# A change to a kernel

A Trainium2 kernel in raw Bass. Each change is traced through the code before it is run; then its result is given, and at the end why.

## The inputs

From the reference program:

~~~python
D_MODEL = 1024
BATCH = 1
SEQ = 1024
DEPTH = 1
GRID_W = 64
CTX_LEN = 256
HEAD_DIM = 64
A_HEADS = 8
A_KV_HEADS = 2
A_WINDOW = 128
A_BLOCK = 128
B_HEADS = 8
NA_MAX_KH = 8
NA_KW = 16
NA_ROW_BLOCK = 2
A_WIDTH = A_HEADS * HEAD_DIM
A_KV_WIDTH = A_KV_HEADS * HEAD_DIM
B_WIDTH = B_HEADS * HEAD_DIM
MIX_WIDTH = A_WIDTH + B_WIDTH
IN_COLS = A_WIDTH + 2 * A_KV_WIDTH + 3 * B_WIDTH
FFN_HIDDEN = -(-8 * D_MODEL // (3 * 256)) * 256
N_MOD = 6
ROPE_BASE = 10000.0
EPS = 1e-6
CHUNK = 64
D_MIX = D_MODEL
D_A = D_MIX // 2
D_B = D_MIX - D_A
A_HEADS_2 = 4
A_HEAD_DIM = D_A // A_HEADS_2
B_HEADS_2 = 4
B_DK = D_B // 2
B_DV = D_B
B_HEAD_K = B_DK // B_HEADS_2
B_HEAD_V = B_DV // B_HEADS_2
B_GATE_RANK = 16
B_GATE_TAU = 16.0
D_FF = 4 * D_MODEL
D_IN = 2 * D_A + 2 * B_DK + 2 * B_DV + B_GATE_RANK
_drawn_inputs = setup_inputs
def setup_inputs(seed=0):
    out = dict(first_inputs(seed))
    for name, value in second_inputs(seed + 1).items():
        if name != "x":
            out[name + "_2"] = value
    return out
def setup_inputs(seed=0):
    import zlib
    import numpy as np
    out = dict(_drawn_inputs(seed))
    spreads = {}
    factors = {'norm1_g': 4.218,
     'qn_a': 8.0,
     'kn_a': 8.0,
     'sink_a': 8.0,
     'qn_b': 8.0,
     'kn_b': 8.0,
     'rpb_b': 8.0,
     'on_a': 3.521,
     'on_b': 3.519,
     'norm2_g': 2.826,
     'gmlp_ln_g_2': 19.262,
     'gmlp_ln_b_2': 45.446,
     'gla_out_g_2': 10.122,
     'gmlp_bs_2': 8.0,
     'gmlp_out_g_2': 6.361,
     'post_mix_g_2': 2.957,
     'pre_ff_g_2': 2.773,
     'post_ff_g_2': 3.1}
    for name, (base, spread) in spreads.items():
        noise = np.random.default_rng([zlib.crc32(name.encode()), seed]).standard_normal(out[name].shape)
        drawn = base * np.exp(spread * noise) if base else spread * noise
        out[name] = __import__('jax').numpy.asarray(drawn.astype(out[name].dtype))
    for name, factor in factors.items():
        out[name] = (out[name] * factor).astype(out[name].dtype)
    return out
~~~

## The kernel

This version passes the check below. Parts that the changes do not touch are left out, as marked.

~~~python
from contextlib import ExitStack
import numpy as np
import concourse.bass as bass
from concourse import mybir
F32 = mybir.dt.float32
F32R = mybir.dt.float32r
ALU = mybir.AluOpType
ACT = mybir.ActivationFunctionType
AX_X = mybir.AxisListType.X
ds = bass.ds
P = 128
D = 1024
S = 1024
# ... lines 14 to 22 left out
PN = 256
# ... lines 24 to 28 left out
PAIRS = 4
# ... lines 30 to 38 left out
def program(nc, t, out):
# ... lines 40 to 53 left out
    ident = fixed("ident", [P])
# ... lines 55 to 104 left out
    probs_s = at("probs", [2, 8 + CTX + NI * GRID], F32, ring)
    masked_s = at("masked", [2, 8 + CTX + NI * GRID], F32, ring + 6720)
    probs, masked = probs_s[:, :, 8:], masked_s[:, :, 8:]
    prob_t = [at("prob_t0", [2, 7 * P], F32, ring + 13440), at("prob_t1", [2, 7 * P], F32, xnr)]
# ... lines 109 to 116 left out
    q_t = at("q_t", [2, 2, 4 * P], F32R, ht + 51200)
# ... lines 118 to 131 left out
    with ctx:
        ps = ctx.enter_context(nc.psum_tensor("ps", [P, 8, 512], F32))
# ... lines 134 to 136 left out
        def early(name):
            early_sems.append(nc.alloc_semaphore(name=name))
            return early_sems[-1]
        consts_in = early("consts_in")
        vec_in, vec_turned, vec_ready, cols_done = early("vec_in"), early("vec_turned"), early("vec_ready"), early("cols_done")
        y_made, y_shared = early("y_made"), early("y_shared")
        modw_in = [early(f"modw_in{j}") for j in range(8)]
        ctx_landed = early("ctx_landed")
        x_in = [sem(f"x_in{j}") for j in range(NT)]
        cond_in, pe_consts_in = early("cond_in"), early("pe_consts_in")
        banks_clear = early("banks_clear")
        ready = sem("ready")
        cond_done = early("cond_done")
        part_done, part_evac, mod_done = early("part_done"), early("part_evac"), early("mod_done")
# ... lines 151 to 154 left out
        hsum_done, hms_done, hrs_done = early("hsum_done"), early("hms_done"), early("hrs_done")
        modb_in, neg_done = early("modb_in"), early("neg_done")
        hn_done, hg_done, roped = early("hn_done"), early("hg_done"), early("roped")
        skewed, pad_done, bias_in = early("skewed"), early("pad_done"), early("bias_in")
        mod2_landed, modx_part, modx_row, modx_stored = (early(x) for x in ("mod2_landed", "modx_part", "modx_row", "modx_stored"))
        kt_tr, kt_hi, kt_lo = early("kt_tr"), early("kt_hi"), early("kt_lo")
        band_in = early("band_in")
# ... lines 162 to 170 stand in the diff
        T_C, T_X, T_O, T_Z, T_M = 0, 2, 10, 18, 26
        def panel_of(w, col):
            return w[0].rearrange("(k p) n -> p k n", p=P)[:, :, col:col + PN] if isinstance(col, int) else \
                w[0].rearrange("(k p) n -> p k n", p=P)[:, :, ds(col, PN)]
        def stage_up():
            return stage[:, :].rearrange("p (k n) -> p k n", k=KT)
        CTX_COLS = [512, 1280, 1536, 1792, 2048]
        done = ExitStack()
        block = done.enter_context(nc.Block())
        def load_weights(sp, p, source, dst=None):
            if isinstance(p, int) and p in SECOND:
                if p > 1:
                    sp.wait_ge(w_lo_done, p - 1)
                sp.dma_start(stage_2[:, :].rearrange("p (k n) -> p k n", k=KT), source).then_inc(w_landed_2, 16)
                return
            if isinstance(p, int) and p - 1 in SECOND:
                sp.wait_ge(w_lo_done, p - 1)
            elif not isinstance(p, int) or p > 0:
                sp.wait_ge(w_lo_done, p)
            sp.dma_start(stage_up() if dst is None else dst, source).then_inc(w_landed, 16)
# ... lines 191 to 231 left out
        def norm_tile(pool, j, before, width, groups=1):
            cols = slice(groups * j, groups * j + groups)
# ... lines 234 to 236 left out
            pool.tensor_scalar(msq[:, cols], sumsq[:, cols], 1.0 / width, EPS, ALU.mult, ALU.add).then_inc(ms_done, 1)
# ... lines 238 to 240 left out
            pool.tensor_tensor(rstd[:, cols], msq[:, cols], neg_half[:, cols], ALU.pow).then_inc(rs_done, 1)
        def sum_tile(act, j, before, source):
# ... lines 243 to 246 left out
            act.activation(junk[:, :], source, ACT.Square, accum_out=sumsq[:, j:j + 1]).then_inc(ss_done, 1)
        def scale_tile(dve, j, b, before, source, gain):
# ... lines 249 to 258 left out
        def turn_tile(pe, j, b, before, bank0=4, step=2):
# ... lines 260 to 268 left out
        def turned_hi(act, j, b, before, bank0=4, at=0, step=2):
            act.wait_ge(tr_done, before + 1)
            act.wait_ge(tr_done, before + j + 1)
            act.activation(tile_cols(ht_hi, j + at), turned(b, bank0, step), ACT.Copy).then_inc(th_done, 1)
        def turned_lo(dve, j, b, before, bank0=4, at=0, step=2):
            dve.wait_ge(th_done, before + j + 1)
            dve.tensor_tensor(tile_cols(ht_lo, j + at), turned(b, bank0, step), tile_cols(ht_hi, j + at).bitcast(F32), ALU.subtract).then_inc(tl_done, 1)
        def norms_pool(pool, n, before, width, groups=1):
# ... lines 277 to 294 left out
        def pair_modulated(dve, i):
            dve.wait_ge(tr_done, 2 * i + 2)
            for k in range(vector_share(i)):
                dst, source, gain, shift = pair_column(i, k)
                done_y = dve.tensor_scalar(dst, source, gain, shift, ALU.mult, ALU.add)
            done_y.then_inc(y_made, 1)
        def pair_shared(act, i):
# ... lines 302 to 306 left out
            for k in range(vector_share(i), KT):
                dst, source, gain, shift = pair_column(i, k)
# ... lines 309 to 312 left out
        def pair_hi(act, i, at):
            act.wait_ge(y_made, i + 1)
            act.wait_ge(y_shared, i + 1)
            for b in range(2):
                act.activation(tile_cols(ht_hi, at + b), pair_rows(i, b), ACT.Copy).then_inc(th_done, 1)
        def pair_lo(dve, i, at):
            for b in range(2):
                dve.wait_ge(th_done, 2 * i + b + 1)
                dve.tensor_tensor(tile_cols(ht_lo, at + b), pair_rows(i, b), tile_cols(ht_hi, at + b).bitcast(F32), ALU.subtract).then_inc(tl_done, 1)
# ... lines 322 to 327 left out
        def split_hi(act, p, slot, used=None):
# ... lines 329 to 333 left out
            act.activation(w_hi[:, slot, :], staged(p)[:, :], ACT.Copy).then_inc(w_hi_done, 1)
        def split_lo(dve, p, slot):
            dve.wait_ge(w_hi_done, p + 1)
            dve.tensor_tensor(w_lo[:, slot, :], staged(p)[:, :], w_hi[:, slot, :].bitcast(F32), ALU.subtract).then_inc(w_lo_done, 1)
        def rows_pe(pe, p, slot, tiles, tiles_before, d0, lag=4, at=0, bank_of=None, weights=None):
# ... lines 339 to 373 left out
        def heads_act(act, panel, p_next, tiles, t0, d0, sq0, bank0=0):
# ... lines 375 to 377 left out
            for j, b in each_tile(act, tiles):
# ... lines 379 to 381 left out
                if kind == "v":
                    act.activation(row_tile(v_nat, t0 + j, col, PN), bank, ACT.Copy).then_inc(dense_evac, 1)
# ... lines 384 to 403 left out
        def heads_scale(dve, panel, tiles, t0, n):
            rows = head_rows(panel, tiles, t0)
            dve.wait_ge(hrs_done, n + 1)
            dve.tensor_tensor(rows, rows, bcast(hrs[:, 0:tiles, 0:panel[2] // HD], 3, HD), ALU.mult).then_inc(hn_done, 1)
        def heads_dve(dve, panel, before, p_next, tiles, t0, d0, sq0, n, mods=None):
            if p_next is not None:
                split_lo(dve, p_next, p_next % 2)
            if before is not None:
                heads_scale(dve, before, tiles, t0, n - 1)
            kind, col, width, gain, _ = panel
            for j in range(tiles):
# ... lines 415 to 421 left out
                if mods is not None and j >= 4:
                    mods(j)
        pool_steps = [0]
        def pool_heads(pool, panel, tiles, t0, n, sums):
            pool_roots(pool, panel, tiles, n, sums)
            pool_gains(pool, panel, tiles, t0, n)
        def pool_roots(pool, panel, tiles, n, sums):
# ... lines 429 to 432 left out
            pool.tensor_scalar(hms[:, 0:tiles, 0:H], hsum[:, 0:tiles, 0:H], 1.0 / HD, EPS, ALU.mult, ALU.add).then_inc(hms_done, 1)
# ... lines 434 to 436 left out
            half = neg_half[:, 0:tiles * H].rearrange("p (t h) -> p t h", h=H)
            pool.tensor_tensor(hrs[:, 0:tiles, 0:H], hms[:, 0:tiles, 0:H], half, ALU.pow).then_inc(hrs_done, 1)
        def pool_gains(pool, panel, tiles, t0, n):
            kind, col, width, gain, turn = panel
            H = width // HD
            rows = head_rows(panel, tiles, t0)
# ... lines 443 to 445 left out
            pool.tensor_tensor(rows, rows, bcast(bcast(head_gain[:, gain, :], 1, tiles), 2, H), ALU.mult).then_inc(hg_done, 1)
            if not turn:
                return
            for g in range(0, tiles, 4):
# ... lines 450 to 454 left out
                part = rows[:, g:g + 4]
                out4 = rot[:, :, 0:width].rearrange("p t (h d) -> p t h d", d=HD)
                for half in range(2):
                    for pos in range(2):
                        a, b = half * 32 + pos * 16, half * 32 + (1 - pos) * 16
                        pool.tensor_tensor(out4[:, :, :, a:a + 16], part[:, :, :, b:b + 16],
                                           bcast(rope[:, 1, g:g + 4, a:a + 16], 2, H), ALU.mult).then_inc(roped, 1)
                pool.wait_ge(roped, pool_steps[0] + 4)
                pool.tensor_tensor(part, part, bcast(rope[:, 0, g:g + 4, :], 2, H), ALU.mult).then_inc(roped, 1)
                pool.wait_ge(roped, pool_steps[0] + 5)
                pool.tensor_tensor(part, part, out4, ALU.add).then_inc(roped, 1)
# ... lines 466 to 476 left out
            dve.wait_ge(modx_part, KT * (h + 1))
            dve.wait_ge(modb_in, 64 * (h + 1))
            for g in range(4):
                one = slice(32 * g, 32 * g + 1)
                dve.tensor_tensor(mod_row[one, :], ps[one, 4 + h, :], mod_row[one, :], ALU.add).then_inc(modx_row, 1)
        def turned_keys(j):
# ... lines 483 to 489 stand in the diff
                if j >= 3:
                    pe.wait_ge(kt_lo, j - 2)
                for h in range(5):
                    col = A_KV + P * h if h < 4 else 0
                    mm = pe.transpose(ps[:, 2 * (j % 3) + h // 4, (h % 4) * P:(h % 4 + 1) * P], k_nat[:, j, col:col + P], ident[:, :])
# ... lines 495 to 506 stand in the diff
                                  ALU.subtract).then_inc(kt_lo, 1)
        def pool_x(pool):
            for q, panel in enumerate(X_PANELS[:7]):
                pool_heads(pool, panel, NT, 0, 3 + q, 6 + NT * (q + 1))
        C_AT = NT - NC
        def pool_c(pool):
# ... lines 513 to 529 left out
        def c_evict(act, s, j):
# ... lines 531 to 533 left out
            if kind == "v":
                act.activation(row_tile(v_nat, NT + j, col, PN), bank, ACT.Copy).then_inc(dense_evac, 1)
                return
            if width < PN:
                act.activation(row_tile(v_nat, NT + j, 0, A_KV), bank[:, A_KV:PN], ACT.Copy)
            act.activation(row_tile(k_nat, NT + j, col, width), bank[:, 0:width], ACT.Copy)
# ... lines 540 to 579 left out
                split_lo(dve, s + 1, (s + 1) % 2)
                c_sum(dve, s, 0)
                if s:
                    pair_modulated(dve, s)
                    pair_lo(dve, s, 2 * s - 2)
                c_sum(dve, s, 1)
        A, B = 0, 1
# ... lines 587 to 594 stand in the diff
                return first, P * (last - first + 1), first - (n - 1)
            if n < 2:
                return 0, 8 * GRID, 7 - 2 * n - 1
            if n >= 6:
                return 4, 8 * GRID, 8 - 2 * n + 7 - 1
            return n - 2, NI * GRID, None
        def chunks(ph, n):
            first, width, _ = local(ph, n)
            return [(NT, P), (NT + 1, P)] + [(first + c, min(P, width - c * P)) for c in range((width + P - 1) // P)]
        def joined(ph, n):
            return ph == A or 2 <= n < 6
        def following(ph, i, n):
            if n + 1 < NB:
                return ph, i, n + 1
            if isinstance(i, int) and i == PAIRS - 1:
                return (B, 0, 0) if ph == A else None
            return ph, i + 1, 0
        def preceding(ph, i, n):
            if n:
                return ph, i, n - 1
# ... lines 615 to 624 stand in the diff
            rows = slice(HD * j, HD * j + HD)
            if ph == A:
                return kt[rows, 4, part, a:a + width]
# ... lines 628 to 647 stand in the diff
            else:
                pe.wait_ge(min_done, 2 * u)
            if ph == A:
                parts = [(0, CTX, S, CTX), (1, 0, first * P, width)]
            else:
                parts = [(0, 0, S, CTX), (0, CTX, first * P, 256), (1, 0, first * P + 256, width - 256)]
            for bank, at0, a, w in parts:
                for m, (x, y) in enumerate(((0, 0), (0, 1), (1, 0))):
                    for j in range(2):
# ... lines 657 to 665 stand in the diff
                pe.wait_ge(pb_evac, u)
            for c, (_, rows) in enumerate(chunks(ph, n)):
                mm = pe.transpose(ps[0:rows, 4 + c // 4, (c % 4) * P:(c % 4 + 1) * P], probs[:, j, c * P:c * P + rows], ident[:, :])
            mm.then_inc(pt_done, 1)
        def pe_values(pe, ph, i, n):
# ... lines 671 to 676 stand in the diff
            for c, (tile, rows) in enumerate(every):
                for j in range(2):
                    col = HD * j if ph == A else A_KV + P * i + HD * j
                    mm = pe.matmul(ps[HD * j:HD * j + HD, 7, 0:P], v_nat[0:rows, tile, col:col + HD],
                                   prob_t[n % 2][0:rows, j, c * P:(c + 1) * P], start=(c == 0), stop=(c == len(every) - 1))
            mm.then_inc(pv_done, 1)
        def pe_turn_o(pe, ph, i, n):
            pe.wait_ge(ot_evac, unit(ph, i, n) + 1)
            pe.transpose(ps[:, 7, P:2 * P], o_t[:, :], ident[:, :]).then_inc(on_done, 1)
        def attention_pe(pe):
            pe_scores(pe, A, 0, 0)
            for ph in (A, B):
                def pair(i, ph=ph):
                    for n in range(NB):
# ... lines 691 to 702 stand in the diff
                    pair(i)
        def each_pair(eng, pair):
            pair(0)
# ... lines 706 to 717 stand in the diff
            act.wait_ge(min_done, 2 * u + j + 1)
            if not isinstance(u, int) or u > 0:
                act.wait_ge(pt_done, 2 * u - 1 + j)
            low = small[:, j, 2:3]
# ... lines 722 to 728 stand in the diff
            u = unit(ph, i, n)
# ... lines 730 to 736 stand in the diff
            act.wait_ge(pv_done, u + 1)
            if not isinstance(u, int) or u > 0:
                act.wait_ge(on_done, u)
            act.activation(o_t[:, :], ps[:, 7, 0:P], ACT.Copy).then_inc(ot_evac, 1)
        def attention_act(act):
            act_exp(act, A, 0, 0, 0)
            act_exp(act, A, 0, 0, 1)
            for ph in (A, B):
# ... lines 745 to 758 stand in the diff
                            if i == PAIRS - 1:
                                if n == 0:
                                    sum_a(act, NT - 1)
                                if 1 <= n < 5:
                                    quarter_act(act, n - 1)
                                if n >= 2:
# ... lines 765 to 773 stand in the diff
            dve.wait_ge(s_done, u + 1)
            if not isinstance(u, int) or u > 0:
                dve.wait_ge(exp_done, 2 * u - 1 + j)
            if ph == A and n == 0:
                head = ds(i + 4 * j, 1)
                dve.tensor_copy(small[:, j, 3:4], neg_sink[:, head])
# ... lines 780 to 782 left out
            if ph == B:
                dve.wait_ge(tab_done, 4 * (i + 1) if joined(ph, n) else 4 * i + 2)
            if not isinstance(i, int):
                dve.memset(small[:, j, 5:6], 0.0)
            if joined(ph, n):
                dve.wait_ge(band_in, 16) if ph == A else dve.wait_ge(bias_in, 32)
                if ph == A:
# ... lines 790 to 798 left out
                dve.wait_ge(bias_in, 32)
                scores, start, out = both[:, CTX:CTX + width], small[:, j, 0:1], masked[:, j, CTX:CTX + width]
                table = edge[:, j, at0:at0 + 8, :].rearrange("p a n -> p (a n)")
            dve.tensor_tensor_reduce(out, scores, table, 1.0, start, ALU.add, ALU.min, small[:, j, 2:3]).then_inc(min_done, 1)
        def dve_p(dve, ph, i, n):
            u = unit(ph, i, n)
# ... lines 805 to 811 stand in the diff
            dve.wait_ge(exp_done, 2 * u + 2)
            if not isinstance(u, int) or u > 0:
                dve.wait_ge(dn_step, u)
            if not isinstance(u, int) or u > 1:
                dve.wait_ge(on_evac, u - 1)
            dve.reciprocal(rden[:, n % 2, :], den[:, n % 2, :, 0]).then_inc(dn_step, 1)
        def dve_on(dve, ph, i, n):
            u = unit(ph, i, n)
            dve.wait_ge(on_done, u + 1)
            dve.wait_ge(dn_step, u + 1)
            dve.tensor_tensor(pair_cols(ph, i, n).rearrange("p (h d) -> p h d", d=HD), ps[:, 7, P:2 * P].rearrange("p (h d) -> p h d", d=HD),
                              bcast(rden[:, n % 2, :], 2, HD), ALU.mult).then_inc(on_evac, 1)
        def dve_edge(dve, i, j):
# ... lines 825 to 830 left out
            dve.scalar_tensor_tensor(out=edge[:, j, :, :], in0=windows, scalar=-1.0, in1=bcast(col_mask[:, :], 1, NE),
                                     op0=ALU.mult, op1=ALU.add).then_inc(tab_done, 1)
        def dve_inner(dve, i, j):
            dve.wait_ge(tab_done, 4 * i + 2 + j)
            dve.tensor_tensor(inner[:, j, CTX:].rearrange("p (r c) -> p r c", c=GRID), edge[:, j, 2:2 + NI, :], bcast(row_mask[:, :], 2, GRID),
                              ALU.add).then_inc(tab_done, 1)
        def attention_dve(dve):
            dve.memset(inner[:, :, 0:CTX], 0.0)
            dve_min(dve, A, 0, 0, 0)
            dve_min(dve, A, 0, 0, 1)
            for ph in (A, B):
                def pair(i, ph=ph):
                    for n in range(NB):
                        ahead, behind = following(ph, i, n), preceding(ph, i, n)
# ... lines 845 to 859 stand in the diff
                                dve_edge(dve, heads, 0)
                                dve_edge(dve, heads, 1)
                            if n == NB - 1:
                                dve_inner(dve, heads, 0)
                        if ph == B and n == 0:
                            dve_inner(dve, i, 1)
                        if ph == B and isinstance(i, int) and i == PAIRS - 1 and 2 <= n < 6:
                            quarter_dve(dve, n - 2)
                each_pair(dve, pair)
        def sync_attention(sp):
# ... lines 870 to 885 left out
            sp.wait_ge(tab_done, 4 * (PAIRS - 1) + 2)
            for j, name in enumerate(("on_a", "on_b")):
                sp.dma_start(on_ab[:, j * AW:(j + 1) * AW], t[name][0].partition_broadcast(P)).then_inc(on_in, 16)
# ... lines 889 to 892 left out
        def quarter_act(act, q):
            act.wait_ge(out_landed, 16)
            done_hi = act.activation(quarter(out_hi0, q), quarter(out_raw, q), ACT.Copy)
            done_hi.then_inc(w_hi_done if q == 3 else quarter_hi, 1)
        def quarter_dve(dve, q):
# ... lines 898 to 901 left out
            low = dve.tensor_tensor(quarter(out_lo0, q), quarter(out_raw, q), quarter(out_hi0, q).bitcast(F32), ALU.subtract)
            if q == 3:
                low.then_inc(w_lo_done, 1)
        def sum_a(act, j):
            if j == 0:
                act.wait_ge(on_evac, 32)
# ... lines 908 to 912 left out
        def out_scale(dve, j):
            dve.wait_ge(rs_done, T_O + j + 1)
            dve.wait_ge(tr_done, T_O + j - 1)
            dst, root = out_row[j % 2], [rstd[:, 2 * j + g:2 * j + g + 1] for g in range(2)]
            for kv in range(2):
                dve.scalar_tensor_tensor(out=dst[:, kv * PN:(kv + 1) * PN].rearrange("p (i d) -> p i d", d=HD),
                                         in0=q_nat[:, j, 0:AW].rearrange("p (i j d) -> p i j d", j=2, d=HD)[:, :, kv, :], scalar=root[0],
                                         in1=on_ab[:, kv * PN:(kv + 1) * PN].rearrange("p (i d) -> p i d", d=HD),
                                         op0=ALU.mult, op1=ALU.mult)
            dve.scalar_tensor_tensor(out=dst[:, AW:D], in0=q_nat[:, j, AW:D], scalar=root[1], in1=on_ab[:, AW:D],
                                     op0=ALU.mult, op1=ALU.mult).then_inc(xn_done, 1)
        def out_turn(pe, j):
# ... lines 925 to 927 left out
            for k in range(KT):
                mm = pe.transpose(ps[:, b + k // 4, (k % 4) * P:(k % 4 + 1) * P], out_row[j % 2][:, k * P:(k + 1) * P], ident[:, :])
# ... lines 930 to 952 left out
        def _(sp):
            sp.dma_start(cond[:, 0, :], t["c"][0].rearrange("(p k) -> p k", k=KT)).then_inc(cond_in, 16)
            sp.dma_start(cond[:, 1, :], t["c_ctx"].rearrange("(p k) -> p k", k=KT)).then_inc(cond_in, 16)
            sp.dma_start(ident[:, :], t["k_ident"]).then_inc(pe_consts_in, 16)
# ... lines 957 to 995 left out
        def _(pe):
# ... lines 997 to 1000 left out
            pe.transpose(ps[:, 3, 0:24], vec_rows[0:24, :], ident[0:24, 0:24]).then_inc(vec_turned, 1)
# ... lines 1002 to 1024 left out
        def _(act):
# ... lines 1026 to 1036 left out
            for j in range(NT):
                act.wait_ge(dense_done, D_X + NT * 8 + j + 1)
                act.activation(v_nat[:, j, X_PANELS[8][1]:X_PANELS[8][1] + PN], ps[:, j % 4, 0:PN], ACT.Copy).then_inc(dense_evac, 1)
# ... lines 1040 to 1099 left out
        def seven(tag, n, kinds, w_up, w_down, rows_at, t_at, act_at, s_at, side_at, tiny_at, first=None):
# ... lines 1101 to 1159 left out
            def late_block(part, g, j):
                cols = slice(j * P, (j + 1) * P)
# ... lines 1162 to 1178 left out
            def square_row(act, j, source):
                if j:
                    act.wait_ge(f.sq, f0.sq + j)
                act.activation(junk[:, :], source, ACT.Square, accum_out=sq_sum[:, j:j + 1]).then_inc(f.sq, 1)
# ... lines 1183 to 1195 left out
            def turn_block(pe, g, j):
# ... lines 1197 to 1203 left out
                source = (half(4 + j, 1), half(j, 0), half(4 + j, 0), half(4 + j, 1), half(j, 1))[g]
# ... lines 1205 to 1207 left out
            def row_hi(act, j):
                act.wait_ge(f.turned, f0.turned + j + 1)
                act.activation(tile_cols(ht_hi, j), turned(j % 2), ACT.Copy).then_inc(f.hi7, 1)
            def row_lo(dve, j):
                dve.wait_ge(f.hi7, f0.hi7 + j + 1)
                dve.tensor_tensor(tile_cols(ht_lo, j), turned(j % 2), tile_cols(ht_hi, j).bitcast(F32), ALU.subtract).then_inc(f.lo7, 1)
            def block_hi(act, g, j):
                act.wait_ge(f.turned, f0.turned + 4 + 4 * g + j + 1)
                act.activation(late_block(0, g, j), bank_late(4 * g + j), ACT.Copy).then_inc(f.hi7, 1)
            def block_lo(dve, g, j):
                dve.wait_ge(f.hi7, f0.hi7 + 4 + 4 * g + j + 1)
                dve.tensor_tensor(late_block(1, g, j), bank_late(4 * g + j), late_block(0, g, j).bitcast(F32), ALU.subtract).then_inc(f.lo7, 1)
            def mix_first(dve, j):
# ... lines 1221 to 1223 left out
                dve.tensor_tensor(a, c, a, ALU.subtract).then_inc(f.mixed, 1)
                dve.wait_ge(f.mixed, f0.mixed + 2 * j + 1)
                dve.tensor_tensor(c, d, c, ALU.subtract).then_inc(f.mixed, 1)
            def mix_second(pool, j):
# ... lines 1228 to 1230 left out
                pool.tensor_tensor(d, d, a, ALU.subtract).then_inc(f.mixed, 1)
            def mix_third(pool, j):
                b, d = half(j, 1), half(4 + j, 1)
                pool.wait_ge(f.mixed, f0.mixed + 12 + j)
                pool.tensor_tensor(b, b, d, ALU.subtract).then_inc(f.mixed, 1)
# ... lines 1236 to 1247 left out
            def weight_hi(act, q, b):
# ... lines 1249 to 1254 left out
                act.activation(w7_hi[w_at(q, b)][:, :, :], w_source(q, b), ACT.Copy).then_inc(f.w_hi, 1)
            def weight_lo(dve, q, b):
                dve.wait_ge(f.w_hi, f0.w_hi + place_of(q, b) + 1)
                dve.tensor_tensor(w7_lo[w_at(q, b)][:, :, :], w_source(q, b), w7_hi[w_at(q, b)][:, :, :].bitcast(F32), ALU.subtract).then_inc(f.w_lo, 1)
# ... lines 1259 to 1313 left out
            def keep(act, q):
# ... lines 1315 to 1317 left out
                act.activation(c1[:, :], bank(q, P1), ACT.Copy).then_inc(f.kept, 1)
# ... lines 1319 to 1340 left out
            def silu_of(act, c, i):
                part = parts(2 * c)[(0, 2, 3, 1)[i]]
                act.wait_ge(f.joined, f0.joined + 14 * c + READY[i])
                act.activation(part, part, ACT.Silu).then_inc(f.silu_done, 1)
            def square_of(act, c, i):
                part = parts(c)[(0, 2, 3, 1)[i]]
                act.wait_ge(f.joined, f0.joined + 7 * c + READY[i])
                act.activation(part, part, ACT.Relu).then_inc(f.silu_done, 1)
                act.wait_ge(f.silu_done, f0.silu_done + 4 * c + i + 1)
                act.activation(part, part, ACT.Square).then_inc(f.acted, 1)
            def gated_of(dve, c, i):
                place = (0, 2, 3, 1)[i]
                part = parts(2 * c + 1)[place]
                dve.wait_ge(f.joined, f0.joined + 14 * c + 7 + READY[i])
                dve.wait_ge(f.silu_done, f0.silu_done + 4 * c + i + 1)
                dve.tensor_tensor(part, gate[:, place, :], part, ALU.mult).then_inc(f.acted, 1)
# ... lines 1357 to 1423 left out
            B = [at(f"{tag}_b{i}", [512], F32, x) for i, x in enumerate(side_at)]
# ... lines 1425 to 1470 left out
            def step_act(act, s):
# ... lines 1472 to 1477 left out
                act.activation(a_hi[r][:, :], a_raw[s % LOOK][:, :], ACT.Copy).then_inc(f.a2_hi, 1)
# ... lines 1479 to 1482 left out
                act.activation(b_hi[r][:, :], b_source(s)[:, :], ACT.Copy).then_inc(f.w2_hi, 1)
            def t_sum(dve, s):
                i, c = s // n, s % n
                if i in (1, 2, 4, 5):
# ... lines 1487 to 1492 left out
                    dve.tensor_tensor(dst[:, :], x[:, :], y[:, :], ALU.subtract).then_inc(f.t_sum, 1)
            def step_dve(dve, s):
# ... lines 1495 to 1498 left out
                dve.tensor_tensor(a_lo[r][:, :], a_raw[s % LOOK][:, :], a_hi[r][:, :].bitcast(F32), ALU.subtract).then_inc(f.a2_lo, 1)
                dve.wait_ge(f.w2_hi, f0.w2_hi + s + 1)
                dve.tensor_tensor(b_lo[r][:, :], b_source(s)[:, :], b_hi[r][:, :].bitcast(F32), ALU.subtract).then_inc(f.w2_lo, 1)
# ... lines 1502 to 1505 left out
            def tile_mm(pe, s, j, last):
                i, c, r = s // n, s % n, s % 4
                bank, cols = down_bank(i, j), slice(j * P, (j + 1) * P)
# ... lines 1509 to 1540 left out
            def copies_act(act, i):
# ... lines 1542 to 1545 left out
                for j in range(4):
                    act.wait_ge(f.bank_done, f0.bank_done + 4 * i + j + 1)
                    act.activation(y_part(j, 0) if i == 0 else y_part(4 + j, 1), down_bank(i, j), ACT.Copy).then_inc(f.y_copy, 1)
# ... lines 1549 to 1685 left out
        OUT_COL = [0, 1, 2, 3, 1, 0]
# ... lines 1687 to 1697 left out
        def out_split_hi(act, x):
# ... lines 1699 to 1701 left out
            act.activation(out_w(x)[0], OUT_STAGE[x][:, :], ACT.Copy).then_inc(w_hi_done, 1)
        def out_split_lo(dve, x):
            dve.wait_ge(w_hi_done, P_O + x + 1)
            dve.tensor_tensor(out_w(x)[1], OUT_STAGE[x][:, :], out_w(x)[0].bitcast(F32), ALU.subtract).then_inc(w_lo_done, 1)
# ... lines 1706 to 1754 left out
        def merge_pool(pool):
            def gained(h, i):
                x, first = OUT_PART[h]
                cols = slice(OUT_COL[x] * PN, (OUT_COL[x] + 1) * PN)
                pool.wait_ge(merged, 4 * h + i + 1)
                pool.tensor_tensor(f1.row(first + i)[:, cols], q_nat[:, first + i, cols], mod_2[:, 2, cols], ALU.mult).then_inc(y_done, 1)
# ... lines 1761 to 1819 left out
        def merge_dve(dve):
            def merge(h, i):
                x, first = OUT_PART[h]
                n, j = 4 * h + i, first + i
                cols = slice(OUT_COL[x] * PN, (OUT_COL[x] + 1) * PN)
# ... lines 1825 to 1829 left out
                dve.tensor_tensor(tmp[:, n % 2, :], out_bank(h, i), mod_2[:, 0, cols], ALU.mult).then_inc(dense_evac, 1)
# ... lines 1831 to 1833 left out
                dve.tensor_tensor(q_nat[:, j, cols], q_nat[:, j, cols], tmp[:, n % 2, :], ALU.add).then_inc(merged, 1)
# ... lines 1835 to 1958 left out
        def swiglu_act(act):
            def beside(act, s):
                if s == 3 * N1 + 4:
                    act.wait_ge(*weights_landed(P_Z))
                    act.activation(z0_hi[:, :], z0_raw[:, :], ACT.Copy).then_inc(w_hi_done, 1)
# ... lines 1964 to 1977 left out
        def swiglu_dve(dve):
            def finish(m):
                j, h, part = x2_part(m)
# ... lines 1981 to 1983 left out
                dve.tensor_tensor(part, part, g2[:, 512 * h:512 * (h + 1)], ALU.mult).then_inc(x2_step, 1)
                dve.wait_ge(x2_step, (m if m < 11 else m - 1 if m > 11 else 15) + 1)
                dve.wait_ge(x1_in[m % 8], 16 * (m // 8 + 1))
                dve.tensor_tensor(part, part, x1_part[m % 8][:, :], ALU.add).then_inc(x2_done, 1)
            def last(j):
                part, product = x2_part(8 + j)[2], x1_part[j]
# ... lines 1990 to 1993 left out
                dve.tensor_tensor(part, part, product[:, :], ALU.add).then_inc(x2_last, 1)
# ... lines 1995 to 1999 left out
            def beside(dve, s):
# ... lines 2001 to 2012 left out
                if s == 3 * N1 + 6:
                    dve.wait_ge(w_hi_done, P_Z + 1)
                    dve.tensor_tensor(z0_lo[:, :], z0_raw[:, :], z0_hi[:, :].bitcast(F32), ALU.subtract).then_inc(w_lo_done, 1)
# ... lines 2016 to 2060 left out
        CH = 64
# ... lines 2062 to 2153 left out
        def turn_ws(pe):
# ... lines 2155 to 2159 left out
            pe.transpose(ps[:, 5, 0:GH], bs_nat[0:GH, :], ident[0:GH, 0:GH]).then_inc(wst_done, 1)
# ... lines 2161 to 2232 left out
        def mixed_values(pe, j):
# ... lines 2234 to 2240 left out
            for a in range(2):
# ... lines 2242 to 2244 left out
                for c in range(2):
                    for b in range(2):
                        rows, cols = slice(CH * b, CH * b + CH), slice(CH * c, CH * c + CH)
# ... lines 2248 to 2281 left out
        def low_rank_act(act):
            act.wait_ge(lr_ones, 1)
            for h in range(2):
                act.wait_ge(lr_done, h + 1)
                act.activation(lr_t[0:RANK, h * 512:(h + 1) * 512], ps[0:RANK, 4 + h, :], ACT.Copy).then_inc(lr_evac, 1)
# ... lines 2287 to 2306 left out
        def turned_qk(act, j):
# ... lines 2308 to 2312 left out
            act.activation(qk_t[:, j % 2, :, :].rearrange("p q n -> p (q n)"), ps[:, 2, :], ACT.Copy).then_inc(tq_evac, 1)
# ... lines 2314 to 2340 left out
        def project_act(act):
            for p in range(10):
                if p == 1:
                    act.wait_ge(lr_in, 16)
                    act.activation(w_lr_hi[:, :, :], w_lr[:, :, :], ACT.Copy).then_inc(lr_split, 1)
# ... lines 2346 to 2350 left out
                for j in range(4 if p == 0 else 0, NT):
# ... lines 2352 to 2358 left out
                    if (p, j) == (3, 3):
                        act.wait_ge(wst_done, 1)
                        act.activation(ws_t[:, :, :].rearrange("p h n -> p (h n)"), ps[:, 4, :], ACT.Copy).then_inc(wst_evac, 1)
                        act.activation(bs_t[:, :], ps[:, 5, 0:GH], ACT.Copy).then_inc(wst_evac, 1)
# ... lines 2363 to 2381 left out
        def gates_dve(dve):
            for g in range(4):
                dve.wait_ge(la_step, 8 + g + 1)
                dve.scalar_tensor_tensor(out=two(la, g), in0=ps[:, 4 + g, :], scalar=0.0, in1=two(la, g),
                                         op0=ALU.min, op1=ALU.subtract).then_inc(la_done, 1)
# ... lines 2387 to 2441 left out
        def project_dve(dve):
            split_z(dve, 1)
            dve.wait_ge(lr_split, 1)
            dve.tensor_tensor(w_lr_lo[:, :, :], w_lr[:, :, :], w_lr_hi[:, :, :].bitcast(F32), ALU.subtract).then_inc(lr_split, 1)
# ... lines 2446 to 2583 left out
        def leave_act(act):
# ... lines 2585 to 2594 left out
            def split(x):
                if x < 5:
                    split_hi(act, P_M + x, (P_M + x) % 2, used=(dense_done, MIX_FREE[x]))
                else:
                    act.wait_ge(w_landed_2, 96)
                    act.wait_ge(dense_done, MIX_FREE[x])
                    act.activation(w_hi[:, (P_M + x) % 2, :], stage_x[:, :], ACT.Copy).then_inc(w_hi_done, 1)
# ... lines 2602 to 2637 left out
        def leave_dve(dve):
            def turned_mixed(j):
                dve.wait_ge(th_done, T_M + j + 1)
                dve.tensor_tensor(ht_lo[:, :, j * P:(j + 1) * P], turned(j % 2),
                                  ht_hi[:, :, j * P:(j + 1) * P].bitcast(F32), ALU.subtract).then_inc(tl_done, 1)
            def evict(h, i):
                x, first = OUT_PART[h]
                j, cols = first + i, slice(OUT_COL[x] * PN, (OUT_COL[x] + 1) * PN)
# ... lines 2646 to 2652 left out
                dve.tensor_tensor(q_nat[:, j, cols], ps[:, i, 0:PN], gain_m[:, cols], ALU.mult).then_inc(dense_evac, 1)
            def split(x):
                if x < 5:
                    split_lo(dve, P_M + x, (P_M + x) % 2)
                else:
                    dve.wait_ge(w_hi_done, P_M + x + 1)
                    dve.tensor_tensor(w_lo[:, (P_M + x) % 2, :], stage_x[:, :], w_hi[:, (P_M + x) % 2, :].bitcast(F32),
                                      ALU.subtract).then_inc(w_lo_done, 1)
# ... lines 2661 to 2768 left out
        def ffn_act(act):
            def square(count, source, total):
                if count:
                    act.wait_ge(e_sq, count)
                act.activation(junk[:, 0:source.shape[1]], source, ACT.Square, accum_out=total).then_inc(e_sq, 1)
# ... lines 2774 to 2786 left out
        def ffn_dve(dve):
# ... lines 2788 to 2794 left out
            def last(j):
                part = f2.y[:, 4 + j, 0:512]
                dve.wait_ge(f2.bank_done, f2.before.bank_done + 24 + j + 1)
                dve.wait_ge(f2.y_add, f2.before.y_add + 24)
                dve.tensor_tensor(part, part, f2.down_bank(6, j), ALU.add).then_inc(e_last, 1)
# ... lines 2800 to 2848 left out
    P=128
# ... lines 2850 to 2891 left out
~~~

## The check

Each version is built for the chip and then run in the instruction-level simulator with its race detector on. The run must end, and the outputs must be finite and agree with the reference within bounds. A version can fail by a data race, a semaphore race, a deadlock, NaN or inf, wrong values, a read of memory that it has not written, or a refusal by the build. The simulator fills memory that was never written with NaN and refuses most reads of bytes that still belong to an earlier tile.

## Change 1, to the kernel above

~~~diff
--- before.py
+++ after.py
@@ -162,9 +162,9 @@
         out_landed, quarter_hi = early("out_landed"), early("quarter_hi")
         on_in = early("on_in")
         (qt_done, qh_done, ql_done, s_done, min_done, exp_done, pt_done, pa_evac, pb_evac,
-         pv_done, ot_evac, on_done, on_evac, dn_step, tab_done) = (early(x) for x in (
+         pv_done, ot_evac, on_done, on_evac, dn_step, tab_done, tail_evac) = (early(x) for x in (
              "qt_done", "qh_done", "ql_done", "s_done", "min_done", "exp_done", "pt_done", "pa_evac", "pb_evac",
-             "pv_done", "ot_evac", "on_done", "on_evac", "dn_step", "tab_done"))
+             "pv_done", "ot_evac", "on_done", "on_evac", "dn_step", "tab_done", "tail_evac"))
         P_C, P_X, P_O = 0, 5, 14
         P_Z = P_O + 6
         P_M = P_Z + 10
@@ -483,7 +483,7 @@
             b = 2 * (j % 3)
             return ps[:, b:b + 2, :].rearrange("p a n -> p (a n)")[:, 0:5 * P].rearrange("p (h n) -> p h n", n=P)
         def keys_pe(pe):
-            pe_turn_q(pe, 0, 0, 0)
+            pe_turn_q(pe, 0, A, 0, 0)
             pe.wait_ge(dense_evac, D_O)
             pe.wait_ge(modx_row, 8)
             for j in range(10):
@@ -495,12 +495,12 @@
                 mm.then_inc(kt_tr, 1)
         def keys_act(act):
             act.wait_ge(*panel_used(P_O - 1))
-            act_q(act, 0, 0, 0)
+            act_q(act, False, A, 0, 0)
             for j in range(10):
                 act.wait_ge(kt_tr, j + 1)
                 act.activation(kt[:, :, 0, j * P:(j + 1) * P], turned_keys(j), ACT.Copy).then_inc(kt_hi, 1)
         def keys_dve(dve):
-            dve_q(dve, 0, 0, 0)
+            dve_q(dve, False, A, 0, 0)
             for j in range(10):
                 dve.wait_ge(kt_hi, j + 1)
                 dve.tensor_tensor(kt[:, :, 1, j * P:(j + 1) * P], turned_keys(j), kt[:, :, 0, j * P:(j + 1) * P].bitcast(F32),
@@ -587,8 +587,12 @@
         NB = NT
         def unit(ph, i, n):
             return 32 * ph + NB * i + n
-        def quad(ph, i, n):
-            return 8 * ph + 2 * i + n // 4
+        def query_turn(ph, i, n):
+            if ph == A:
+                return 0 if isinstance(i, int) and i == 0 and n < 4 else 4 * i + n // 2 - 1
+            if isinstance(i, int) and i == 0 and n < 4:
+                return 4 * PAIRS - 1 + n // 2
+            return 4 * PAIRS + 2 * i + n // 4
         def local(ph, n):
             if ph == A:
                 first, last = max(n - 1, 0), min(n + 1, NT - 1)
@@ -615,10 +619,23 @@
             if isinstance(i, int) and i == 0:
                 return (A, PAIRS - 1, NB - 1) if ph == B else None
             return ph, i - 1, NB - 1
-        def next_quad(ph, i, n):
+        def next_turn(ph, i, n):
+            if n % (2 if ph == A else 4):
+                return None
             if n < 4:
-                return ph, i, 4
-            return following(ph, i, NB - 1)
+                return ph, i, n + 4
+            if isinstance(i, int) and i == PAIRS - 1:
+                return (B, 0, n - 4) if ph == A else None
+            return ph, i + 1, n - 4
+        def turned_queries(beside_tails):
+            return (ps[:, 5, 2 * P:4 * P] if beside_tails else ps[:, 6, :]).rearrange("p (b n) -> p b n", n=P)
+        def query_slots(beside_tails, n, part):
+            tiles = 2 if beside_tails else 4
+            return q_t[:, n // 4, part, (n % 4) * P:(n % 4 + tiles) * P].rearrange("p (b n) -> p b n", n=P)
+        def has_tail(ph, n):
+            return ph == A and len(chunks(ph, n)) > 4
+        def tails_through(i, n):
+            return 6 * i + min(n, 6)
         def pair_cols(ph, i, n):
             return q_nat[:, n, ds(AW * ph + P * i, P)]
         def keys_of(ph, i, j, part, a, width):
@@ -628,20 +645,22 @@
             if isinstance(i, int):
                 return kt[rows, i, part, a:a + width]
             return kt[rows, ds(i, 1), part, a:a + width].squeeze(1)
-        def pe_turn_q(pe, ph, i, n):
-            g = quad(ph, i, n)
-            if isinstance(g, int) and g == 0:
+        def pe_turn_q(pe, tails, ph, i, n):
+            g = query_turn(ph, i, n)
+            if g == 0:
                 pe.wait_ge(roped, ROPED)
                 pe.wait_ge(hg_done, 10)
             else:
                 pe.wait_ge(ql_done, g)
-            for b in range(4):
-                mm = pe.transpose(ps[:, 6, b * P:(b + 1) * P], pair_cols(ph, i, n + b), ident[:, :])
+            if tails:
+                pe.wait_ge(tail_evac, tails - 1)
+            for b in range(2 if tails else 4):
+                mm = pe.transpose(turned_queries(tails)[:, b, :], pair_cols(ph, i, n + b), ident[:, :])
             mm.then_inc(qt_done, 1)
         def pe_scores(pe, ph, i, n):
             u = unit(ph, i, n)
             first, width, _ = local(ph, n)
-            pe.wait_ge(ql_done, quad(ph, i, n) + 1)
+            pe.wait_ge(ql_done, query_turn(ph, i, n) + 1)
             if isinstance(u, int) and u == 0:
                 pe.wait_ge(kt_hi, 10)
                 pe.wait_ge(kt_lo, 10)
@@ -657,9 +676,27 @@
                         mm = pe.matmul(ps[:, 2 * j + bank, at0:at0 + w], q_t[HD * j:HD * j + HD, n // 4, x, (n % 4) * P:(n % 4 + 1) * P],
                                        keys_of(ph, i, j, y, a, w), start=(m == 0), stop=(m == 2))
             mm.then_inc(s_done, 1)
+        def pe_turn_a(pe, i, n, j):
+            u = unit(A, i, n)
+            pe.wait_ge(exp_done, 2 * u + j + 1)
+            if u:
+                pe.wait_ge((pa_evac, pb_evac)[j], u)
+            every = chunks(A, n)
+            for c in range(4):
+                mm = pe.transpose(ps[:, 4 + 2 * j, c * P:(c + 1) * P], probs[:, j, c * P:(c + 1) * P], ident[:, :])
+            if has_tail(A, n):
+                if j == 0:
+                    pe.wait_ge(tail_evac, tails_through(i, n - 1))
+                    pe.wait_ge(ql_done, 1 + 4 * i + (n + 1) // 2)
+                mm = pe.transpose(ps[:, 5, j * P:(j + 1) * P], probs[:, j, 4 * P:5 * P], ident[:, :])
+            mm.then_inc(pt_done, 1)
         def pe_turn_p(pe, ph, i, n, j):
             u = unit(ph, i, n)
             pe.wait_ge(exp_done, 2 * u + j + 1)
+            if u == NB * PAIRS and j == 0:
+                pe.wait_ge(pa_evac, u)
+                pe.wait_ge(tail_evac, 6 * PAIRS)
+                pe.wait_ge(ql_done, 4 * PAIRS + 1)
             if j:
                 pe.wait_ge(pa_evac, u + 1)
             elif not isinstance(u, int) or u > 0:
@@ -671,6 +708,8 @@
             u = unit(ph, i, n)
             pe.wait_ge(pa_evac, u + 1)
             pe.wait_ge(pb_evac, u + 1)
+            if has_tail(ph, n):
+                pe.wait_ge(tail_evac, tails_through(i, n))
             if not isinstance(u, int) or u > 0:
                 pe.wait_ge(on_evac, u)
             every = chunks(ph, n)
@@ -691,12 +730,20 @@
                         ahead, behind = following(ph, i, n), preceding(ph, i, n)
                         if ahead:
                             pe_scores(pe, *ahead)
-                        pe_turn_p(pe, ph, i, n, 0)
-                        if behind:
-                            pe_values(pe, *behind)
-                        if n % 4 == 0 and next_quad(ph, i, n):
-                            pe_turn_q(pe, *next_quad(ph, i, n))
-                        pe_turn_p(pe, ph, i, n, 1)
+                        if ph == A:
+                            if behind:
+                                pe_values(pe, *behind)
+                            pe_turn_a(pe, i, n, 0)
+                            pe_turn_a(pe, i, n, 1)
+                            if next_turn(ph, i, n):
+                                pe_turn_q(pe, 1 + tails_through(i, n - 1 if n else 0), *next_turn(ph, i, n))
+                        else:
+                            pe_turn_p(pe, ph, i, n, 0)
+                            if behind:
+                                pe_values(pe, *behind)
+                            if next_turn(ph, i, n):
+                                pe_turn_q(pe, 0, *next_turn(ph, i, n))
+                            pe_turn_p(pe, ph, i, n, 1)
                         if behind:
                             pe_turn_o(pe, *behind)
                 for i in range(PAIRS):
@@ -706,12 +753,12 @@
             with eng.Fori(1, PAIRS - 1) as i:
                 pair(i)
             pair(PAIRS - 1)
-        def act_q(act, ph, i, n):
-            g = quad(ph, i, n)
-            act.wait_ge(qt_done, g + 1)
-            if not isinstance(g, int) or g >= 2:
-                act.wait_ge(s_done, 4 * (g - 1))
-            act.activation(q_t[:, n // 4, 0, :], ps[:, 6, :], ACT.Copy).then_inc(qh_done, 1)
+        def act_q(act, beside_tails, ph, i, n):
+            u = unit(ph, i, n)
+            act.wait_ge(qt_done, query_turn(ph, i, n) + 1)
+            if not isinstance(u, int) or u >= NB:
+                act.wait_ge(s_done, u - NB + (2 if beside_tails else 4))
+            act.activation(query_slots(beside_tails, n, 0), turned_queries(beside_tails), ACT.Copy).then_inc(qh_done, 1)
         def act_exp(act, ph, i, n, j):
             u = unit(ph, i, n)
             _, width, _ = local(ph, n)
@@ -722,7 +769,14 @@
             first = 7 if ph == A else 8
             act.activation(probs_s[:, j, first:8 + CTX + width], masked_s[:, j, first:8 + CTX + width], ACT.Exp, bias=low,
                            scale=-1.0, accum_out=den[:, n % 2, j, 0:1]).then_inc(exp_done, 1)
-        def turned_p(ph, n):
+        def act_tail(act, i, n):
+            act.wait_ge(pt_done, 2 * unit(A, i, n) + 2)
+            if next_turn(A, i, n):
+                act.wait_ge(qt_done, query_turn(*next_turn(A, i, n)) + 1)
+            act.activation(prob_t[n % 2][:, :, 4 * P:5 * P], ps[:, 5, 0:2 * P].rearrange("p (j n) -> p j n", n=P), ACT.Copy).then_inc(tail_evac, 1)
+        def turned_p(ph, n, j):
+            if ph == A:
+                return 4 * P, ps[:, 4 + 2 * j, :]
             cols = P * len(chunks(ph, n))
             return cols, ps[:, 4:6, :].rearrange("p a n -> p (a n)")[:, 0:cols]
         def act_p(act, ph, i, n):
@@ -730,7 +784,7 @@
             act.wait_ge(pt_done, 2 * u + 1)
             if not isinstance(u, int) or u > 1:
                 act.wait_ge(pv_done, u - 1)
-            cols, source = turned_p(ph, n)
+            cols, source = turned_p(ph, n, 0)
             act.activation(prob_t[n % 2][:, 0, 0:cols], source, ACT.Copy).then_inc(pa_evac, 1)
         def act_o(act, ph, i, n):
             u = unit(ph, i, n)
@@ -745,14 +799,23 @@
                 def pair(i, ph=ph):
                     for n in range(NB):
                         ahead, behind = following(ph, i, n), preceding(ph, i, n)
-                        act_p(act, ph, i, n)
-                        if behind:
-                            act_o(act, *behind)
+                        if ph == A:
+                            if behind:
+                                act_o(act, *behind)
+                            act_p(act, ph, i, n)
+                            if has_tail(ph, n):
+                                act_tail(act, i, n)
+                            if next_turn(ph, i, n):
+                                act_q(act, True, *next_turn(ph, i, n))
+                        else:
+                            act_p(act, ph, i, n)
+                            if behind:
+                                act_o(act, *behind)
                         for j in range(2):
                             if ahead:
                                 act_exp(act, *ahead, j)
-                        if n % 4 == 0 and next_quad(ph, i, n):
-                            act_q(act, *next_quad(ph, i, n))
+                        if ph == B and next_turn(ph, i, n):
+                            act_q(act, False, *next_turn(ph, i, n))
                         if ph == B and isinstance(i, int):
                             if i == 0 and n:
                                 sum_a(act, n - 1)
@@ -765,9 +828,10 @@
                                     act.wait_ge(on_evac, unit(B, i, n - 2) + 1)
                                     sum_b(act, n - 2)
                 each_pair(act, pair)
-        def dve_q(dve, ph, i, n):
-            dve.wait_ge(qh_done, quad(ph, i, n) + 1)
-            dve.tensor_tensor(q_t[:, n // 4, 1, :], ps[:, 6, :], q_t[:, n // 4, 0, :].bitcast(F32), ALU.subtract).then_inc(ql_done, 1)
+        def dve_q(dve, beside_tails, ph, i, n):
+            dve.wait_ge(qh_done, query_turn(ph, i, n) + 1)
+            dve.tensor_tensor(query_slots(beside_tails, n, 1), turned_queries(beside_tails), query_slots(beside_tails, n, 0).bitcast(F32),
+                              ALU.subtract).then_inc(ql_done, 1)
         def dve_min(dve, ph, i, n, j):
             u = unit(ph, i, n)
             first, width, at0 = local(ph, n)
@@ -805,7 +869,7 @@
             dve.wait_ge(pt_done, 2 * u + 2)
             if not isinstance(u, int) or u > 1:
                 dve.wait_ge(pv_done, u - 1)
-            cols, source = turned_p(ph, n)
+            cols, source = turned_p(ph, n, 1)
             dve.tensor_copy(prob_t[n % 2][:, 1, 0:cols], source).then_inc(pb_evac, 1)
         def dve_sums(dve, ph, i, n):
             u = unit(ph, i, n)
@@ -845,15 +909,23 @@
                         if ahead:
                             dve_min(dve, *ahead, 0)
                             dve_min(dve, *ahead, 1)
-                        dve_sums(dve, ph, i, n)
-                        if ahead is None:
-                            dve.wait_ge(on_in, 32)
-                            out_scale(dve, 0)
-                        dve_p(dve, ph, i, n)
-                        if n % 4 == 1 and next_quad(ph, i, n):
-                            dve_q(dve, *next_quad(ph, i, n))
-                        if behind:
-                            dve_on(dve, *behind)
+                        if ph == A:
+                            dve_p(dve, ph, i, n)
+                            if behind:
+                                dve_on(dve, *behind)
+                            dve_sums(dve, ph, i, n)
+                            if next_turn(ph, i, n):
+                                dve_q(dve, True, *next_turn(ph, i, n))
+                        else:
+                            dve_sums(dve, ph, i, n)
+                            if ahead is None:
+                                dve.wait_ge(on_in, 32)
+                                out_scale(dve, 0)
+                            dve_p(dve, ph, i, n)
+                            if n % 4 == 1 and next_turn(ph, i, n - 1):
+                                dve_q(dve, False, *next_turn(ph, i, n - 1))
+                            if behind:
+                                dve_on(dve, *behind)
                         if following(ph, i, NB - 1) and (ph == B or isinstance(i, int) and i == PAIRS - 1):
                             heads = 0 if ph == A else i + 1
                             if n == NB - 2:
~~~

### Trace

1. Hunks in order.
- Adds semaphore `tail_evac`.
- `keys_pe/act/dve`: new first argument (`0`/`False`), still bank 6, four tiles.
- `quad` becomes `query_turn`, the count for `qt_done`, `qh_done`, `ql_done`.
- `next_turn`, `turned_queries` (bank 5 columns 256:512, or bank 6), `query_slots`, `has_tail`, `tails_through`.
- `pe_turn_q`: two or four transposes, waits `tail_evac`; `pe_scores` waits by `query_turn`.
- `pe_turn_a`: head j into bank 4+2j, fifth chunk into bank 5 columns 0:256; `pe_turn_p` gains waits at u=32.
- `pe_values` waits `tail_evac`; PE order for A changes.
- `act_q`, `act_tail`, `turned_p(…, j)`, `act_p`; ACT order.
- `dve_q`, `dve_p`; DVE order.

2. Turn numbering. With NB=8 and PAIRS=4, the issue order is as follows. Keys gives g=0 (tiles 0-3). A,i=0: n=0→(A,0,4) g=1; n=2→(A,0,6) g=2; n=4→(A,1,0) g=3; n=6→(A,1,2) g=4. In A generally, the turn at even n has g=4i+n/2+1. At i=3: 13, 14, then (B,0,0)=15, (B,0,2)=16. B: (B,0,4)=16+0+1=17, (B,1,0)=18, (B,1,4)=19, up to (B,3,4)=23. The sequence has no gaps. `pe_scores` for odd n uses n//2: (A,1,1) gives 3 and (B,0,3) gives 16, the turns that hold those tiles.

3. Tails. `chunks` is 2 context chunks plus width/128. n=0 and n=7 have 2 local tiles (4 chunks); n=1..6 have 3 (5 chunks). That makes six tails per pair, `tails_through(i,n)=6i+min(n,6)`, and a total of 24, matching `6 * PAIRS`.

4. Symbolic indices. `if g == 0`, `if u:` and `if tails:` have no `isinstance` guards, but PE runs `for i in range(PAIRS): pair(i)`, so i is an int there. On ACT and DVE, which use `Fori`, the new code has `4*i + const`, `i + 1`, and `isinstance` tests. `act_q` tests `not isinstance(u, int)` first. `query_slots` and `has_tail` depend only on n. `act_tail`'s `if next_turn(...)` tests a tuple or None. No truth test falls on a register.

5. Bank 5, PE writes against readers. The readers are `act_tail`, `act_q(True)` and `dve_q(True)`.
- Tail write at unit (i,n) waits `tail_evac >= tails_through(i,n-1)`, which covers all earlier tails, and `ql_done >= 1+4i+(n+1)//2`. At (0,1) this is 2, so turn 1 is done. At (0,2) it is 2; turn 2 is issued later in that unit. At (0,3) it is 3. At (3,6) it is 16, so turn 15 is done. `ql_done` follows `qh_done`, so both reads are finished. The j=1 tail write follows on the same sequencer after those waits.
- Turn write waits `ql_done >= g` and `tail_evac >= tails-1`. At (0,0) that is 0; at (1,0) 6; at (0,2) 1; at (0,6) 5. These cover all tails before the current unit.
- Could the current unit's `act_tail` read while the turn is written? It waits `pt_done >= 2u+2` and, at even n, `qt_done >= g+1`, so it reads after. At odd n the next PE write to bank 5 is the tail of n+1, which waits for this tail. For n=7→0, the turn at (i+1,0) waits 6(i+1). The bank has no overlap here.

6. Bank 5, ACT against DVE. The Trainium skill, PSUM — Partial Sum Buffer, counts two engines reading one bank and quadrant at once as a collision. `dve_q` waits `qh_done` from `act_q`. That op sits after `act_tail` on ACT, and the same page gives ScalarE's queue as strict FIFO. The next `act_tail` waits `pt_done`, whose tail write waited for `ql_done` per step 5. The reads are serial.

7. Banks 4 and 6. `pe_turn_a` j=0 waits `pa_evac >= u` and j=1 waits `pb_evac >= u`, the previous unit's reader of each bank. At u=0, bank 6 was last read by the keys `dve_q`; `pe_scores(A,0,0)` already waited `ql_done >= 1`, and `kt_lo >= 10` covers banks 0-5. `act_p` reads bank 4 after `pt_done >= 2u+1`, while PE writes only 5 and 6. `dve_p` reads bank 6 after 2u+2. Into B: u=32, j=0 writes banks 4-5 after `pa_evac` 32, `tail_evac` 24 and `ql_done` 17 (turn 16), plus `pb_evac >= 32` from the `elif`. That last wait also guards turn 17's write to bank 6, issued later in the unit.

8. `q_t` reuse. `act_q(True)` for target u overwrites the slots of units u-8 and u-7, so it needs `s_done >= u-6`, which is `u - NB + 2`. Target (A,1,0) needs 2; (B,0,2), u=34, needs 28 for units 26 and 27. With four tiles, (B,0,4), u=36, needs 32 for units 28-31. Targets below 8 fill untouched slots of row 1. `dve_q` inherits the order through `qh_done`. The transpose source `pair_cols` is read before `dve_on` of that tile, by way of the scores chain.

9. `prob_t` tail columns 512:640. `act_tail` has no `pv_done` wait of its own. `act_p` just ahead waits `pv_done >= u-1`, and `act_o(behind)` waits `pv_done >= u`, so the values of u-2 have been read. `pe_values` waits `tail_evac >= tails_through(i,n)` when five chunks are read; with four chunks it reads only 0:512, which `act_p` and `dve_p` write.

10. `probs`. `act_exp(u+1, j)` waits `pt_done >= 2u+1+j`. The increment sits on the last transpose of head j, tail included, and the same page states matmuls complete in program order.

11. Bank 7. `pe_values(u-1)` waits `on_evac >= u-1`. `dve_on(u-1)` reads after `on_done >= u`. `act_o(u)` needs `pv_done >= u+1`, which itself needs `on_evac >= u`. No two engines overlap on the bank.

12. Progress in unit u of A.
- PE: scores(u+1) needs `min_done` 2u+2 (DVE unit u-1) and a turn issued at least three units earlier. values(u-1) needs evacuations of u-1 and `dve_on(u-2)`, which follows `turn_o(u-2)` at the end of PE unit u-1. `turn_a` needs exp(u), from ACT unit u-1.
- The `ql_done` wait needs `dve_q` of unit u-1. On DVE it is preceded by min(u), `dve_p(u-1)`, `dve_on(u-2)` and sums(u-1). `dve_on(u-2)` needs `turn_o(u-2)`, already issued by PE. `act_q` precedes the exps on ACT.
- `turn_o(u-1)` needs `act_o(u-1)`, first on ACT in unit u.
- `act_q`'s `s_done` need is at most u+4-6. `dve_on(u-1)` needs `dn_step >= u`, given in DVE unit u-1.
- Could ACT wait on a later DVE step? exp(u+1) needs min(u+1), first in DVE unit u, which needs scores(u+1) and exp(u). No cycle forms.

13. `den` and `rden`. exp(u+1) writes parity (n+1)%2; its last reader, sums(u-1), precedes min(u+1) on DVE, and exp waits for that min. sums(u) overwrites `rden` after waiting `on_evac >= u-1`. The sink lines of `dve_min` (780-782) are left out.

14. Legality and build. Transposes are fp32 128×128 inside one bank. Each op has one PSUM input, and shapes match: [128,2,128] for the tail and the query pairs. One more semaphore is allocated; the total cannot be counted because lines 133-154 are partly left out.

15. No fault was found in the printed lines. The riskiest new access is the sharing of bank 5 between tails and query turns. It is closed by `act.wait_ge(qt_done, query_turn(*next_turn(A, i, n)) + 1)` and `pe.wait_ge(ql_done, 1 + 4 * i + (n + 1) // 2)`. The remaining risk lies in orderings that rest on queue order, in steps 6, 9 and 13. The version is expected to pass.

Verdict before the run: it passes the check (chance of passing: 80 in 100).

### Result

The version passed the check. It also gave the right result on a Trainium2 chip.

## Why change 1 passed

A near version failed with a data race:

~~~text
PsumBankConflict: PSUM bank conflict (core 0): PE WRITE(ps) and the earlier DVE READ(ps) both use PSUM bank 5, partitions 0-31, and nothing orders them: the earlier instruction is DVE instruction #170 and engine PE is only synchronized with DVE instructions through #168.
Prior Instruction I-8306 : DVE TensorTensor wait:S[qh_done]>=2 out=[dt.float32r@q_t_101_set+1536:[[2048, 128], [1, 256]]] in=[dt.float32@ps_set+2816:[[4096, 128], [1, 256]], dt.float32@q_t_101_set+1024:[[2048, 128], [1, 256]]] op=AluOpType.subtract  update:S[ql_done]++1
[cut]
~~~

From that version to this one:

~~~diff
--- before.py
+++ after.py
@@ -688,5 +688,5 @@
                 if j == 0:
                     pe.wait_ge(tail_evac, tails_through(i, n - 1))
-                    pe.wait_ge(ql_done, 4 * i + (n + 1) // 2)
+                    pe.wait_ge(ql_done, 1 + 4 * i + (n + 1) // 2)
                 mm = pe.transpose(ps[:, 5, j * P:(j + 1) * P], probs[:, j, 4 * P:5 * P], ident[:, :])
             mm.then_inc(pt_done, 1)
~~~

The tightest place is PSUM bank 5, now shared by the tail transposes (columns 0:256) and the query turns (columns 256:512). The rule comes from the Trainium skill, PSUM — Partial Sum Buffer: two engines on one bank and quadrant collide even on disjoint columns, so the guard must go by bank. The message applies the same rule.

The line that keeps it is `pe.wait_ge(ql_done, 1 + 4 * i + (n + 1) // 2)` in `pe_turn_a`. The keys turn is number 0, so the turn issued at unit (0,0) is number 1, and its `dve_q` brings `ql_done` to 2. The tail write at (0,1) waits for 1+0+1=2.

The near version lacks the `1 +` and waits for 1, which the keys turn already meets. Its message names the reader: I-8306 waits `qh_done>=2` and reads `ps_set+2816` = 5×512+256, so it is `dve_q` of turn 1. The PE write is cut off; it is likely the (0,1) tail into `ps[:, 5, 0:128]`. The wait on `pb_evac` in `pe_values`, just ahead of that write on PE, reaches only `dve_p`, earlier on DVE than `dve_q`, consistent with synchronisation through #168 against #170. The near version on a chip: not run.

The trace in hindsight. The forecast was right. Step 5 decided it, with the value 2 at (0,1) covering turn 1; step 15 named that wait as a closing line. Step 7 is false in "PE writes only 5 and 6": while `act_p` reads bank 4, `pe_turn_o` can write bank 7 and the next `pe_scores` banks 0-3; none of these is bank 4, so the conclusion stands. Step 12's "`dve_q` of unit u-1" holds at odd n only; at even n the wait is met by the turn of unit u-2. Only step 14's uncounted semaphore total and step 13's left-out sink lines were open. The pass settles the semaphore space, and the race detector accepted the queue-order arguments of steps 6, 9 and 13.

To carry over. When a change puts two users into disjoint columns of one PSUM bank, check each TensorE write against the last ScalarE and VectorE read of that bank. Recount the semaphore threshold on the first trips, including increments made before the loop.
